# A change to a kernel

A Trainium2 kernel in Tile. Each change is traced through the code before it is run; then its result is given, and at the end why.

## The inputs

From the reference program:

~~~python
D_MODEL = 1024
BATCH = 1
SEQ = 128
DEPTH = 1
DEC_BATCH = 1
DEC_SEQ = 2048
PAST_LEN = 128
GRID_W = 64
MIX_WIDTH = D_MODEL
A_WIDTH = MIX_WIDTH // 2
B_WIDTH = MIX_WIDTH - A_WIDTH
HEAD_DIM = 64
A_HEADS = A_WIDTH // HEAD_DIM
DECAY_LORA = 64
ICLR_LORA = 64
IN_WIDTH = 4 * A_WIDTH + 4 * B_WIDTH
IN_SPLITS = tuple(int(s) for s in np.cumsum([A_WIDTH] * 4 + [B_WIDTH] * 3))
NORM_EPS = 1e-6
GN_EPS = 64e-5
kernel_name = "bidir_rwkv7_shortconv_hybrid_dit_step"
_drawn_inputs = setup_inputs
def setup_inputs(seed: int = 0) -> dict:
    key = jax.random.key(seed)
    ks = jax.random.split(key, 32)
    f32 = jnp.float32
    L = DEPTH
    def nrm(k, shape, s):
        return jax.random.normal(k, shape, f32) * s
    return {
        "x_prompt": nrm(ks[0], (BATCH, SEQ, D_MODEL), 1.0),
        "x_sample": nrm(ks[1], (DEC_BATCH, DEC_SEQ, D_MODEL), 1.0),
        "c": nrm(ks[2], (DEC_BATCH, D_MODEL), 1.0),
        "state_wkv": nrm(ks[3], (DEC_BATCH, DEPTH, 2, A_HEADS, HEAD_DIM, HEAD_DIM), 0.5),
        "c_ctx": nrm(ks[4], (D_MODEL,), 1.0),
        "w_ada": nrm(ks[5], (L, D_MODEL, 3 * D_MODEL), 0.5 * D_MODEL ** -0.5),
        "b_ada": nrm(ks[6], (L, 3 * D_MODEL), 0.02),
        "norm_g": 1.0 + nrm(ks[7], (L, D_MODEL), 0.02),
        "w_in": nrm(ks[8], (L, D_MODEL, IN_WIDTH), D_MODEL ** -0.5),
        "shift_mu": jax.random.uniform(ks[9], (L, 3, A_WIDTH), f32),
        "decay_w0": jax.random.uniform(ks[10], (L, 2, A_WIDTH), f32, -4.0, 1.0),
        "decay_down": nrm(ks[11], (L, 2, D_MODEL, DECAY_LORA), D_MODEL ** -0.5),
        "decay_up": nrm(ks[12], (L, 2, DECAY_LORA, A_WIDTH), 0.5 * DECAY_LORA ** -0.5),
        "iclr_bias": nrm(ks[13], (L, 2, A_WIDTH), 0.5),
        "iclr_down": nrm(ks[14], (L, 2, D_MODEL, ICLR_LORA), D_MODEL ** -0.5),
        "iclr_up": nrm(ks[15], (L, 2, ICLR_LORA, A_WIDTH), 0.5 * ICLR_LORA ** -0.5),
        "kk_scale": 0.85 + nrm(ks[16], (L, A_WIDTH), 0.05),
        "ka_scale": 1.0 + nrm(ks[17], (L, A_WIDTH), 0.05),
        "bonus_rk": nrm(ks[18], (L, A_WIDTH), 0.1),
        "gn_w": 1.0 + nrm(ks[19], (L, A_WIDTH), 0.02),
        "gn_b": nrm(ks[20], (L, A_WIDTH), 0.02),
        "conv_w": nrm(ks[21], (L, 3, B_WIDTH), 3.0 ** -0.5),
        "w_out": nrm(ks[22], (L, MIX_WIDTH, D_MODEL), MIX_WIDTH ** -0.5),
        "final_g": 1.0 + nrm(ks[23], (D_MODEL,), 0.02),
    }
def setup_inputs(seed=0):
    import zlib
    import numpy as np
    out = dict(_drawn_inputs(seed))
    spreads = {}
    factors = {'state_wkv': 8.0, 'gn_w': 8.0, 'gn_b': 8.0, 'final_g': 2.904}
    for name, (base, spread) in spreads.items():
        noise = np.random.default_rng([zlib.crc32(name.encode()), seed]).standard_normal(out[name].shape)
        drawn = base * np.exp(spread * noise) if base else spread * noise
        out[name] = __import__('jax').numpy.asarray(drawn.astype(out[name].dtype))
    for name, factor in factors.items():
        out[name] = (out[name] * factor).astype(out[name].dtype)
    return out
~~~

## The kernel

This version passes the check below. Parts that the changes do not touch are left out, as marked.

~~~python
import numpy as np
from contextlib import ExitStack
import concourse.bass as bass
from concourse import mybir
from concourse.masks import make_identity
F32 = mybir.dt.float32
F32R = mybir.dt.float32r
BF16 = mybir.dt.bfloat16
AF = mybir.ActivationFunctionType
ALU = mybir.AluOpType
PSUM = bass.MemoryType.PSUM
DRAM = bass.MemoryType.DRAM
NT = 2176
NCTX = 128
BLK = [(0, 384), (384, 384), (768, 384), (1152, 384), (1536, 384), (1920, 256)]
THIRD = [(0, 1), (2, 3), (4, 5)]
DEC = 0.6065306597126334
V_MU, V_W0, V_IB, V_KK, V_KA, V_RK, V_GW, V_GB, V_CW, V_NG, V_BSH, V_BSC, V_C, V_CC = (
    0, 12, 20, 28, 32, 36, 40, 44, 48, 60, 68, 76, 84, 92)
NV = 100
D_MU1, D_MUH, D_W0H, D_IBH, D_KA2, D_RKQ, D_GWH, D_GBH, D_CWH = 0, 12, 24, 32, 40, 44, 48, 52, 56
ND = 68
OPS = dict(al0=0, rh0=1, ka0=2, be0=3, be1=0, ka1=1, rh1=2, al1=3)
class Ctx:
    pass
class Pool:
    def __init__(self, K, name, side, bufs=1, space=None):
        kw = dict(space=space) if space else {}
        self.cm = K.tc.tile_pool(name=name, bufs=bufs, side=side, reuse_waits="tile", **kw)
        self.tile = self.cm.__enter__().tile
    def close(self):
        self.cm.__exit__(None, None, None)
def phase1(K):
    nc, tc, A, S = K.nc, K.tc, K.A, K.S
    V, G, P, T = nc.vector, nc.gpsimd, nc.scalar, nc.tensor
# ... lines 36 to 44 left out
    idt = cp.tile([128, 128], F32, name="idt")
    make_identity(nc, idt)
    vec = cp.tile([128, NV], F32, name="vec")
    nc.sync.dma_start(vec[:], A["vec"])
    ones = tp.tile([128, 128], F32, tag="pv", name="ones", bufs=1)
    nc.sync.dma_start(ones[:], A["cst"][:, 0:128])
    onr = cp.tile([128, 128], F32R, name="onr")
    V.tensor_copy(onr[:], ones[:])
    onf = cp.tile([128, 128], F32R, name="onf")
    V.tensor_scalar(onf[:], ones[:], 0.0, 1.0, ALU.mult, ALU.add)
    smask = ca.tile([128, 384], BF16, name="smask")
    eps = cp.tile([128, 1], F32, name="eps")
    V.memset(eps[:], 1e-6)
    nln2 = cp.tile([128, 1], F32, name="nln2")
    V.memset(nln2[:], -0.6931471805599453)
    dv = cp.tile([128, ND], F32, name="dv")
    def ts(o, i, s1, s2=None, o0=ALU.mult, o1=ALU.add, eng=V):
        if s2 is None:
            eng.tensor_scalar(o, i, s1, None, o0)
        else:
            eng.tensor_scalar(o, i, s1, s2, o0, o1)
# ... lines 66 to 73 left out
    def vcol(i):
        return vec[:, i:i + 1]
    def dcol(i):
        return dv[:, i:i + 1]
    def load_up():
        raw = ta_.tile([128, 2, 2, 512], F32, tag="x", name="upraw", bufs=1)
        for h in range(2):
            nc.sync.dma_start(raw[h * 64:h * 64 + 64], A["wup"].rearrange("n (d p) c -> p n d c", d=2))
        parts = ca.tile([128, 8, 512], F32R, tag="upx", name="ups")
        hi, lo = [parts[:, i:i + 4].rearrange("p (n d) c -> p n d c", d=2) for i in (0, 4)]
        for n in range(2):
            V.tensor_copy(hi[:, n], raw[:, n])
            V.tensor_tensor(lo[:, n], raw[:, n], hi[:, n].bitcast(F32), ALU.subtract)
            for d in range(2):
                up[n, d] = (hi[:, n, d], lo[:, n, d])
    kept = set()
    def load_w(cb):
        w = wp.tile([128, 2, 8, 128], F32R, tag="w", name=f"w{cb}_{K.u()}", bufs=4)
        if cb in kept:
            nc.sync.dma_start(w[:].bitcast(F32), S["wsp"][cb])
            return w
        raw = wp.tile([128, 8, 128], F32, tag="wr", name=f"wr{cb}_{K.u()}", bufs=2)
        nc.sync.dma_start(raw[:], A["win"][cb])
        P.copy(w[:, 0], raw[:])
        V.tensor_tensor(w[:, 1], raw[:], w[:, 0].bitcast(F32), ALU.subtract)
        nc.sync.dma_start(S["wsp"][cb], w[:].bitcast(F32))
        kept.add(cb)
        return w
    def run(gen):
        for _ in gen:
            pass
    def make_h(j, x):
        t0, n = BLK[j]
        xt, rt = x
        hh = (hr if j in (0, 3) else hl).tile([128, 2, 8, 384], F32R, tag="h", name=f"h{j}")
# ... lines 109 to 120 left out
    def dense(w, hh, n, nm):
        ps = pmm.tile([128, 384], F32, tag="mm", name=f"mm{nm}_{K.u()}")
        products(ps, w, hh, n, range(8))
        return ps
    def products(ps, w, hh, n, ks):
        for k in ks:
            T.matmul(ps[:, :n], w[:, 0, k], hh[:, 0, k, :n], start=k == 0, stop=False)
            T.matmul(ps[:, :n], w[:, 0, k], hh[:, 1, k, :n], start=False, stop=False)
            T.matmul(ps[:, :n], w[:, 1, k], hh[:, 0, k, :n], start=False, stop=k == 7)
    sc = cp.tile([128, 8, 2], F32, name="silu_c")
    th = tp.tile([128, 8, 2], F32, tag="silth", name="silth")
# ... lines 132 to 136 left out
    def load_x(j, pool=ta_, tag="x"):
        t0, n = BLK[j]
        xt = pool.tile([128, 8, 384], F32, tag=tag, name=f"x{j}")
        nc.sync.dma_start(xt[:, :, :n], A["xt"].rearrange("(k p) t -> p k t", p=128)[:, :, t0:t0 + n])
        return xt
    scp = cp.tile([128, 8, 32], F32, name="scp")
    G.memset(scp[:], 0.0)
    V.tensor_copy(scp[:, :, 0:2], sc[:])
    sel = cp.tile([128, 2], F32, name="sel")
    nc.sync.dma_start(sel[:], A["cst"][:, 512:514])
    def mod_rows(ps, wt, ks):
        for i, k in enumerate(ks):
            q = 32 * (k % 4)
            T.matmul(ps[q:q + 32, :], scp[:, k, :], wt[:, i, :], start=k < 4, stop=k >= 4)
    def parts_of(t_, n, nm, eng):
        hi = ta_.tile([128, 384], F32R, tag="hsh", name=f"hsh{nm}", bufs=1)
        lo = ta_.tile([128, 384], F32R, tag="vt", name=f"hsl{nm}", bufs=1)
        P.copy(hi[:, :n], t_[:, :n])
        eng.tensor_tensor(lo[:, :n], t_[:, :n], hi[:, :n].bitcast(F32), ALU.subtract)
        return hi, lo
    def part_sum(o, t_, n, nm, eng=G):
        hi, lo = parts_of(t_, n, nm, eng)
        ps = pax.tile([128, 384], F32, tag="ax", name=f"ps{nm}")
        T.matmul(ps[:, :n], o[:], hi[:, :n], start=True, stop=False)
        T.matmul(ps[:, :n], o[:], lo[:, :n], start=False, stop=True)
        return ps
    def norm(*a):
        run(norm_steps(*a))
        return xb[a[0]]
    def norm_steps(j, xt, eng=G):
        t0, n = BLK[j]
        acc = ta_.tile([128, 384], F32, tag="kk" if j == 1 else "nrm", name=f"ssq{j}", bufs=1)
        P.activation(acc[:, :n], xt[:, 0, :n], AF.Square)
        for k in range(1, 8):
            sq = ta_.tile([128, 384], F32, tag="t", name=f"sqx{j}_{k}", bufs=2)
# ... lines 172 to 181 left out
    hsl = [hr.tile([128, 8, 512], F32, tag="h", name="wadas0")]
    hsl += [hl.tile([128, 12, 512], F32, tag="h", name=f"wadas{i}") for i in range(1, 3)]
# ... lines 184 to 187 left out
    def first_products(ws, ks):
        n = BLK[0][1]
        if ks[0] == 0:
            psf.extend(pmm.tile([128, 384], F32, tag="mm", name=f"mmf{i}_{K.u()}") for i in range(len(ws)))
        for ps, w in zip(psf[-len(ws):], ws):
            products(ps, w, hs[0], n, ks)
    psm = {}
    for i, b in enumerate((0, 2, 1, 3)):
        pr = pmm.tile([128, 512], F32, tag="mm", name=f"psrow{b}")
# ... lines 197 to 207 left out
        rows = tp.tile([128, 512], F32, tag="pv", name=f"modrow{b}", bufs=1)
        V.tensor_copy(rows[:], pr[:])
        hf = b % 2
        if hf not in psm:
            psm[hf] = pax.tile([128, 8, 2], F32, tag="ax", name=f"psmod{hf}")
        for cb in range(4):
            T.matmul(psm[hf][:, b // 2 * 4 + cb, :], rows[:, cb * 128:(cb + 1) * 128], sel[:], start=True, stop=True)
        if b >= 2:
            gs = cp.tile([128, 4, 2], F32, name=f"gs{hf}")
            sh = cp.tile([128, 4, 2], F32, name=f"sh{hf}")
# ... lines 218 to 233 left out
    NRAW = 2
    rawl = [cp.tile([128, 6, 66], F32, name=f"rawl{i}") for i in range(NRAW)]
    rawc = [cp.tile([128, 130], F32, name=f"rawc{i}") for i in range(1)]
# ... lines 237 to 242 left out
    NPP = 1
    pp = [[ca.tile([128, 6, 65], F32, name=f"pp{d}_{i}") for i in range(NPP)] for d in range(2)]
# ... lines 245 to 247 left out
    carry = cp.tile([128, 2, 3, 64], F32, name="vcarry")
    cnt = dict(raw=0, rawc=0, pp=0)
    def rot(lst, key):
        i = cnt[key]
        cnt[key] = i + 1
        return lst[i % len(lst)]
    def lat_off(j):
        return 128 if j == 0 else 0
    def shifted(ps, j, mi, g, nm, bufs=2):
        t0, n = BLK[j]
        lo = lat_off(j)
        R = (n - lo) // 64
        rp = rot(rawl, "raw")
        P.copy(rp[:, :R, 1:65], ps[:, lo:n].rearrange("p (r c) -> p r c", c=64))
        q1 = tp.tile([128, 384], F32, tag="q1", name=f"q1{nm}_{K.u()}", bufs=2)
        P.activation(q1[:, :n], ps[:, :n], AF.Identity, scale=dcol(D_MU1 + mi * 4 + g))
        s = tp.tile([128, 384], F32, tag="sh", name=f"sh{nm}_{K.u()}", bufs=2)
# ... lines 265 to 269 left out
        o = ta_.tile([128, 384], F32, tag="or" if nm == "v" else f"o{nm}", name=f"o{nm}_{K.u()}", bufs=bufs)
        V.scalar_tensor_tensor(o[:, :n], s[:, :n], dcol(D_MUH + mi * 4 + g), q1[:, :n], ALU.mult, ALU.add)
        return o
    def spill(name, g, j, t_, nm):
        t0, n = BLK[j]
        dst = S[f"ops{name[2]}"][OPS[name]] if name in OPS else S[name]
        nc.sync.dma_start(dst[g * 128:(g + 1) * 128, t0:t0 + n], t_[:, :n])
    def mixA(g, j, ws, hh, lw, pre):
        t0, n = BLK[j]
        nch = n // 64
        tl = lambda tag, b=1: (tp if tag == "sg" else ta_).tile([128, 384], F32, tag=tag, name=f"{tag}_{g}_{j}_{K.u()}", bufs=b)
# ... lines 281 to 295 left out
        for d in range(2):
            cs = slice(g * 128, g * 128 + 128)
            def lup(which):
                ps = pmm.tile([128, 384], F32, tag="mm", name=f"up{which}_{K.u()}")
                hi, lo = up[which, d]
                x = lw[which * 2 + d]
                T.matmul(ps[:, :n], hi[:, cs], x[:, :n], start=True, stop=False)
                T.matmul(ps[:, :n], lo[:, cs], x[:, :n], start=False, stop=True)
                return ps
# ... lines 305 to 346 left out
    def gateA(g, j, ws, hh, bsum):
        t0, n = BLK[j]
        tl = lambda tag, b=1: (tp if tag == "sg" else ta_).tile([128, 384], F32, tag=tag, name=f"{tag}_{g}_{j}_{K.u()}", bufs=b)
        wv, wg = ws
        vS = shifted(dense(wv, hh, n, "v"), j, 2, g, "v", 1)
        psv = pax.tile([128, 3, 128], F32, tag="ax", name=f"psv{g}_{j}")
        for i in range(n // 128):
            T.transpose(psv[:, i, :], vS[:, i * 128:(i + 1) * 128], idt[:])
        vt = ta_.tile([128, 3, 128], F32, tag="vt", name=f"vt{g}_{j}", bufs=1)
# ... lines 356 to 360 left out
        mn = ta_.tile([128, 3, 2], F32, tag="vmean", name=f"vmean{g}_{j}", bufs=1)
        V.tensor_reduce(mn[:, :m], heads(psv), mybir.AxisListType.X, ALU.add)
        V.scalar_tensor_tensor(heads(vt), mn[:, :m].unsqueeze(3).broadcast_to((128, m, 2, 64)), -1.0 / 64, heads(psv), ALU.mult, ALU.add)
        nc.sync.dma_start(S["vt"][t0:t0 + n, g * 128:(g + 1) * 128].rearrange("(a p) c -> p a c", p=128), vt[:, :n // 128])
# ... lines 365 to 367 left out
        sg = tg
# ... lines 369 to 374 left out
    def convB(g, j, ws, hh):
        t0, n = BLK[j]
        lo = lat_off(j)
        R = (n - lo) // 64
# ... lines 379 to 381 left out
        ct = tp.tile([128, 384], F32, tag="q1", name=f"ct{g}_{j}", bufs=2)
# ... lines 383 to 385 left out
        def taps(o, prev, mid, nxt):
            ts(o, mid, cw[1])
            if prev is not None:
                V.scalar_tensor_tensor(o, prev, cw[0], o, ALU.mult, ALU.add)
            if nxt is not None:
                V.scalar_tensor_tensor(o, nxt, cw[2], o, ALU.mult, ALU.add)
        o = tp.tile([128, 7, 64], F32, tag="ob", name=f"ob{g}_{j}", bufs=2)
# ... lines 393 to 403 left out
        pv = tp.tile([128, 8, 64], F32, tag="pv", name=f"pv{g}_{j}", bufs=1)
# ... lines 405 to 421 left out
    def gateB(g, j, ws, hh, conv):
# ... lines 423 to 425 left out
        R = (n - lo) // 64
# ... lines 427 to 429 left out
        sg = tp.tile([128, 384], F32, tag="sg", name=f"sgb{g}_{j}", bufs=2)
# ... lines 431 to 433 left out
        bsv = tp.tile([128, 7, 64], F32, tag="pv", name=f"bsv{g}_{j}", bufs=1)
        dst = S["mixT"][512 + g * 128:640 + g * 128]
        if lo:
            V.tensor_tensor(oc, oc, sg[:, 0:128], ALU.mult)
            V.tensor_tensor(oc, oc, psb[:, 0:128], ALU.mult)
            nc.sync.dma_start(dst[:, 0:128], oc)
        V.tensor_tensor(bsv[:, 1:1 + R, :], r3(sg[:, lo:n]), r3(psb[:, lo:n]), ALU.mult)
        if g >= 2:
            cr = carry[:, g - 2, 2, :]
            if j:
                V.tensor_copy(bsv[:, 0, :], cr)
            if j < 5:
                V.tensor_copy(cr, bsv[:, R, :])
        V.tensor_tensor(o[:, :m, :], o[:, :m, :], bsv[:, 1 - back:1 - back + m, :], ALU.mult)
        tok = t0 + lo - 64 * back
        nc.sync.dma_start(dst[:, tok:tok + 64 * m], o[:, :m, :])
    def gate_rows():
        for b in range(2):
            pr = pmm.tile([128, 512], F32, tag="mm", name=f"psgr{b}")
            for k2 in range(4):
                wt = wp.tile([128, 2, 512], F32, tag="wr", name=f"wgate{b}{k2}", bufs=2)
                nc.sync.dma_start(wt[:], A["wada"][4 + b][:, k2 * 2:k2 * 2 + 2])
                mod_rows(pr, wt, (k2 * 2, k2 * 2 + 1))
                yield
            rows = tp.tile([128, 512], F32, tag="pv", name=f"gaterow{b}", bufs=1)
            P.copy(rows[:], pr[:])
            yield
            yield
            pg = pmm.tile([2, 512], F32, tag="mm", name=f"psgate{b}")
            T.matmul(pg[:], sel[:], rows[:], start=True, stop=True)
            gr = tp.tile([2, 512], F32, tag="pv", name=f"gate{b}", bufs=1)
            nc.sync.dma_start(gr[:], A["bgate"][:, b * 512:(b + 1) * 512].broadcast_to((2, 512)))
            V.tensor_tensor(gr[:], pg[:], gr[:], ALU.add)
            nc.sync.dma_start(S["gate"][:, b * 512:(b + 1) * 512], gr[:])
    up = {}
    def lora_down(j, wd, wi, pre):
        n = BLK[j][1]
        nm = j % 2
        lw = [ta_.tile([128, 384], F32R, tag=f"lw{i}_{nm}", name=f"lw{i}_{j}") for i in range(4)]
        for which, (w, fn) in enumerate(((wd, AF.Tanh), (wi, AF.Copy))):
            ps = pre[which] if pre else dense(w, hs[j], n, f"l{which}")
            f = tp.tile([128, 384], F32, tag="q1", name=f"lf{which}_{j}", bufs=2)
            P.activation(f[:, :n], ps[:, :n], fn)
            for d in range(2):
                a, b = slice(d * 64, d * 64 + 64), slice(64 - d * 64, 128 - d * 64)
                t_ = lw[which * 2 + d]
                V.tensor_copy(t_[a, :n], f[a, :n])
                V.tensor_tensor(t_[b, :n], f[a, :n], t_[a, :n].bitcast(F32), ALU.subtract)
        return lw
    def coming(j, j2):
        yield from norm_steps(j, load_x(j))
        yield from make_h(j, xb[j])
        yield from norm_steps(j2, load_x(j2))
    for t3, js in enumerate(THIRD):
        wd, wi = wlora if t3 == 0 else (load_w(32), load_w(33))
        lws, pre, conv, sums = {}, {}, {}, {}
        more = coming(*THIRD[t3 + 1]) if t3 < 2 else iter(())
        WA, WB = ((4, 0), (8, 12)), ((20, 24), (28, 16))
        early = gate_rows() if t3 == 0 else iter(())
        def prepare(j):
            if j not in hs:
                if t3 == 0:
                    pre[0] = psf[2:]
                    mraw = ta_.tile([128, 384], F32, tag="t", name="smaskraw", bufs=2)
                    nc.sync.dma_start(mraw[:], A["cst"][:, 128:512])
                    V.tensor_copy(smask[:], mraw[:])
                run(make_h(j, xb[j]))
            lws[j] = lora_down(j, wd, wi, psf[:2] if j == 0 else None)
        def turn(h, ga, gb):
            nonlocal more
            wa = [load_w(cb + ga) for cb in WA[h]] if t3 or ga or h else ws0
            first = t3 and not ga and not h
            wb = [load_w(cb + gb[0]) for cb in WB[gb[1]]] if gb and not first else []
            for j in js:
                if j not in lws:
                    prepare(j)
                if h == 0:
                    sums[j] = mixA(ga, j, wa, hs[j], lws[j], pre.pop(j, None))
                else:
                    gateA(ga, j, wa, hs[j], sums[j])
                if ga:
                    next(more, None)
                if wb:
                    partB(gb[0], j, gb[1], wb)
                next(early, None)
                if ga:
                    next(more, None)
                if ga == 3 and h and j == js[0] and t3 < 2:
                    run(more)
                    j2 = THIRD[t3 + 1][1]
                    more = make_h(j2, xb[j2])
            if first:
                wb = [load_w(cb + gb[0]) for cb in WB[gb[1]]]
                for j in js:
                    partB(gb[0], j, gb[1], wb)
        def partB(g, j, h, wb):
            if h == 0:
                conv[g, j] = convB(g, j, wb, hs[j])
            else:
                gateB(g, j, wb, hs[j], conv.pop((g, j)))
        if t3 == 0:
            prepare(js[0])
            prepare(js[1])
            load_up()
        for g in range(4):
            turn(0, g, (g, 0) if t3 < 2 else (g // 2, g % 2))
            turn(1, g, (g, 1) if t3 < 2 else None)
        run(more)
        if t3 == 2:
            for p in (pax, ta_, hr, ca):
                p.close()
            early = K.early()
            for g in (2, 3):
                for h in range(2):
                    wb = [load_w(cb + g) for cb in WB[h]]
                    for j in js:
                        partB(g, j, h, wb)
                        for _ in range(4):
                            next(early, None)
        for _ in early:
            pass
    for p in (pmm, tp, hl, wp, cp):
        p.close()
def layout(I):
    f = lambda n: np.asarray(I[n], np.float32)
    x = np.ascontiguousarray(np.concatenate([f("x_prompt")[0], f("x_sample")[0]], 0))
    xt = np.ascontiguousarray(x.T)
    w = f("w_in")[0]
    dn = [np.concatenate([f(n)[0, 0], f(n)[0, 1]], 1) for n in ("decay_down", "iclr_down")]
    w = np.concatenate([w] + dn, 1)
    win = np.ascontiguousarray(w.reshape(8, 128, 34, 128).transpose(2, 1, 0, 3))
    wup = np.stack([f("decay_up")[0].reshape(128, 512), f("iclr_up")[0].reshape(128, 512)])
    wada = np.ascontiguousarray(f("w_ada")[0].reshape(8, 128, 6, 512).transpose(2, 1, 0, 3))
    b = f("b_ada")[0]
    rows = [f("shift_mu")[0].reshape(-1), f("decay_w0")[0].reshape(-1), f("iclr_bias")[0].reshape(-1), f("kk_scale")[0],
            f("ka_scale")[0], f("bonus_rk")[0], f("gn_w")[0], f("gn_b")[0], f("conv_w")[0].reshape(-1), f("norm_g")[0],
            b[:1024], b[1024:2048], f("c")[0], f("c_ctx")]
    vec = np.ascontiguousarray(np.concatenate(rows).reshape(NV, 128).T)
    cst = np.zeros((128, 516), np.float32)
    cst[:64, :64] = 1
    cst[64:, 64:128] = 1
    for s in range(2):
        cst[s::32, 512 + s] = 1
        cst[np.arange(128) // 32 % 2 == s, 514 + s] = 1
    cst[:, 128:512] = (np.arange(384) % 64 != 0).astype(np.float32)
    return dict(x=x, xt=xt, win=win, wup=wup, wada=wada, vec=vec, cst=cst)
SCR = {}
for _d in range(2):
    SCR[f"ops{_d}"] = (4, 512, NT)
    SCR[f"pc{_d}"] = (512, 34)
SCR.update(vt=(NT, 512), sg=(512, NT), q=(512, NT), mixT=(1024, NT))
NST = 17
MORD = ("F", "GD", "", "Q")
ON_DVE = ""
LA = 3
NRR = 2
ORDER_END = ('LbbbL', 'UU', 'U', '', 'BBB', '', '', '', '')
ORDER = ('LbbbL', '', 'U', 'U', 'U', '', 'BBB', '', '')
def phase2(K):
    nc, tc, A, S = K.nc, K.tc, K.A, K.S
    V, G, P, T = nc.vector, nc.gpsimd, nc.scalar, nc.tensor
    D = nc.sync.dma_start
    MF, MG, ME = (0, 1), (0, 1), (2, 3)
    B = Ctx()
    O = Ctx()
    O.scaled = None
    def setup_first():
        O.r0 = Pool(K, "p2r0", "right")
        O.rI = Pool(K, "p2rI", "right")
        O.r1 = Pool(K, "p2r1", "right")
        O.pm = Pool(K, "p2m", "right", 2, PSUM)
        B.msk = O.r0.tile([128, 4, 128], F32, name="msk")
        B.mkg = O.r0.tile([128, 2, 128], F32, name="mkg")
        for i, j in enumerate((0, 2, 4, 5)):
            D(B.msk[:, i], A["msk"][:, j, 0:128])
        for i, j in enumerate((1, 3)):
            D(B.mkg[:, i], A["msk"][:, j, 64:192])
        B.I2 = O.r0.tile([128, 64], F32, name="I2")
        D(B.I2[:], A["i2"])
        B.idt = O.r0.tile([128, 128], F32, name="idt2")
        D(B.idt[:], A["idt"])
        B.hm = O.r0.tile([128, 2], F32, name="hm")
        D(B.hm[:], A["cst"][:, 514:516])
        B.slots = []
        for i in range(2):
            new_slot(O.r0)
        B.rr = ring(O.r1, NRR, [128, 5, 8, 64], "rr", presetR)
    def new_slot(pool):
        i = len(B.slots)
        B.slots.append([tuple(pool.tile([128, 8, w], F32, tag=f"{n}{i}{d}", name=f"{n}{i}{d}", bufs=1) for n, w in (("F", 128), ("GA", 128), ("Q", 64))) for d in range(2)])
    def spare(i, name, dt):
        tags = ["F10", "GA10", "F11", "GA11", "F00", "F01", "GA00", "GA01"]
        if i >= 8:
            return O.rI.tile([128, 1024], dt, tag="ab", name=name, bufs=2)
        return O.r0.tile([128, 1024], dt, tag=tags[i], name=name, bufs=1)
    def setup_rest():
        O.l0 = Pool(K, "p2l0", "left")
        O.l1 = Pool(K, "p2l1", "left")
        O.p2 = Pool(K, "p2s", "left", 2, PSUM)
        O.pS = Pool(K, "p2S", "left", 4, PSUM)
        O.r2 = Pool(K, "p2r2", "right")
        new_slot(O.r2)
        cp = O.l0
        vec = cp.tile([128, 4], F32, name="vec2")
        D(vec[:], A["vec"][:, V_GW:V_GW + 4])
        B.gwh = cp.tile([128, 4], F32, name="gwh")
        V.tensor_scalar(B.gwh[:], vec[:], 0.5, None, ALU.mult)
        B.geps = cp.tile([128, 1], F32, name="geps")
        V.memset(B.geps[:], 64e-5)
        B.pc = cp.tile([64, 2, 8, 34], F32, name="pc")
        for d in range(2):
            D(B.pc[:, d], S[f"pc{d}"].rearrange("(e c) n -> c e n", c=64))
        lt = ring(O.l1, 2, [128, 2, 8, 128], "stl", lambda t_: presetS(vl(t_)))
        rt = ring(O.l1, 2, [128, 2, 2, 8, 64], "str", presetS)
        B.lt, B.rt = lambda: vl(lt()), rt
        B.bu = O.l1.tile([128, 16, 32], F32, name="bu")
        B.zb = O.l1.tile([128, 2, 8, 64], F32, name="zb")
        zero(B.zb)
    def ring(pool, n, shape, name, init=None):
        l = [pool.tile(shape, F32, name=f"{name}{i}") for i in range(n)]
        if init:
            for t_ in l:
                init(t_)
        st = [0]
        def get():
            st[0] += 1
            return l[(st[0] - 1) % n]
        return get
    def copy(k, dst, src, negate=False):
        if negate:
            if k in ON_DVE:
                V.tensor_scalar(dst, src, -1.0, None, ALU.mult)
            else:
                P.activation(dst, src, AF.Copy, scale=-1.0)
        else:
            (V.tensor_copy if k in ON_DVE else P.copy)(dst, src)
    def zero(t_):
        G.memset(t_[:], 0.0)
    i2b = lambda n: B.I2[:].unsqueeze(1).broadcast_to((128, n, 64))
    def presetR(t_):
        V.tensor_copy(t_[:, 2], i2b(8))
    def vl(t_):
        return t_[:].rearrange("p h u (b t) -> p b h u t", b=2)
    def presetS(t_):
        for hd in range(2):
            V.tensor_copy(t_[0:64, 0, hd], B.I2[0:64].unsqueeze(1).broadcast_to((64, 8, 64)))
    def tl(shape, tag, b, pool=None, dt=F32):
        return (pool or O.l0).tile(shape, dt, tag=tag, name=f"{tag}_{K.u()}", bufs=b)
    stages = []
    for p in range(4):
        for b in range(4):
            stages.append([(0, [(p, 2 + 8 * b + u) for u in range(8)], b), (1, [(p, 2 + 8 * (3 - b) + u) for u in range(8)], 3 - b)])
    stages.insert(15, [(d, [(u // 2, u % 2) for u in range(8)], None) for d in range(2)])
    def load(dst, d, k, units, part):
        a, b = part.start, part.stop
        p, c0 = units[0]
        n = len(units)
        src = S[f"ops{d}"][k]
        if p == units[-1][0]:
            D(dst[part], src[p * 128 + a:p * 128 + b, c0 * 64:(c0 + n) * 64].rearrange("p (u t) -> p u t", t=64))
        else:
            src = src[p * 128:(p + n // 2) * 128, 0:128].rearrange("(g p) t -> p g t", p=128)[part]
            for u in range(2):
                D(dst[part].rearrange("p (g u) t -> p u g t", u=2)[:, u], src[:, :, u * 64:u * 64 + 64])
    def load_v(dst, units):
        if units[0][0] == units[-1][0]:
            p, c0 = units[0]
            D(dst.rearrange("t u h v -> t u (h v)"), S["vt"][c0 * 64:(c0 + 8) * 64, p * 128:(p + 1) * 128].rearrange("(u t) c -> t u c", t=64))
        else:
            for u in range(2):
                D(dst.rearrange("t (g u) h v -> t u g (h v)", u=2)[:, u], S["vt"][u * 64:u * 64 + 64, :].rearrange("t (g c) -> t g c", g=4))
    H0, H1, FULL = slice(0, 64), slice(64, 128), slice(0, 128)
    def rows64(i):
        return slice(i * 64, i * 64 + 64)
    def place(u, hd):
        return hd if u < 4 else 1 - hd
    def load_stk(t_, g, k, us):
        units = g.units[us]
        p, c0 = units[0]
        src = S[f"ops{g.d}"][k]
        n = 4 if p == units[-1][0] else 2
        for i in range(4 // n):
            dst = t_[0:64, 1, :, us.start + n * i:us.start + n * (i + 1)]
            x = src[(p + i) * 128:(p + i + 1) * 128, c0 * 64:(c0 + n) * 64]
            if t_ is g.rt:
                D(dst.rearrange("c h u t -> c h (u t)"), x.rearrange("(h c) t -> c h t", h=2))
            else:
                for hd in range(2):
                    D(dst[:, hd], x[hd * 64:hd * 64 + 64].rearrange("c (u t) -> c u t", t=64))
    def half(g, n):
        h = n if g.d == 0 else 1 - n
        return slice(h * 4, h * 4 + 4)
    def partL(s):
        st = Ctx()
        st.g = []
        for gi, (d, units, blk) in enumerate(stages[s]):
            g = Ctx()
            st.g.append(g)
            g.d, g.units, g.blk = d, units, blk
            g.rr = B.rr()
            if blk is None:
                for i, k in ((0, 0), (1, 1), (3, 2), (4, 3)):
                    load(g.rr[:, i], d, k, units, FULL)
            else:
                p, c0 = units[0]
                src = S[f"ops{d}"][:, p * 128:(p + 1) * 128, c0 * 64:(c0 + 8) * 64]
                for i, k in ((0, 0), (3, 2)):
                    D(g.rr[:, i:i + 2].rearrange("p k u t -> p k (u t)"), src[k:k + 2].rearrange("k p t -> p k t"))
        return st
    def partM(s, st):
        at = S["at"][s]
        for gi, g in enumerate(st.g):
# ... lines 746 to 749 left out
            def transposes():
                pq = O.pm.tile([128, 4, 128], F32, tag="m", name=f"psQ{s}_{gi}")
                for k in range(4):
                    T.transpose(pq[:, k, :], rr[:, 4, 2 * k:2 * k + 2, :].rearrange("p u t -> p (u t)"), B.idt[:])
                copy("q", g.Q, pq[:])
            def product(dst, w, x, mask, nm):
                ps = [O.pm.tile([128, 4, 128], F32, tag="m", name=f"ps{nm}{s}_{gi}_{m}") for m in range(2)]
                for i in range(4):
                    for m in range(2):
                        for hd in range(2):
                            u, r = m * 4 + i, rows64(hd)
                            T.matmul(ps[m][rows64(place(u, hd)), i, :].rearrange("p (a b) -> p a b", b=64), w[r, u, :], x[r, :, u, :], start=True, stop=True)
                for m in range(2):
                    V.tensor_tensor(dst[:, m * 4:m * 4 + 4, :], ps[m][:], mask.unsqueeze(1).broadcast_to((128, 4, 128)), ALU.mult)
            def blocks():
                dg = tl([128, 8, 32], "dg", 1, O.rI)
                P.activation(dg[:], g.GA[:, :, 64:96], AF.Identity, scale=B.hm[:, 0:1])
                V.scalar_tensor_tensor(dg[:], g.GA[:, :, 96:128], B.hm[:, 1:2], dg[:], ALU.mult, ALU.add)
                nc.scalar.dma_start(at[gi * 8:gi * 8 + 8].rearrange("u s b j i -> (s b j) u i"), dg[:])
            ops = dict(Q=transposes, F=lambda: product(g.F, rr[:, 0], rr[:, 2:4], B.msk[:, MF[d]], "F"),
                       G=lambda: product(g.GA, rr[:, 4], rr[:, 1::-1], B.mkg[:, MG[d]], "G"), D=blocks)
# ... lines 771 to 775 left out
        at = S["at"][s]
# ... lines 777 to 799 left out
    def first_states(g):
        for u, (p, c) in enumerate(g.units):
            if g.blk is None and c == g.d:
                G.memset(g.sv[0:64, u], 0.0)
            elif g.blk is not None and c == (2 if g.d == 0 else 33):
                D(g.sv[0:64, u], S["sti"][:, g.d, 2 * p:2 * p + 2, :])
    def center_states():
        x = O.rI.tile([64, 16, 64], F32, tag="ab", name="st0", bufs=2)
        D(x[:], A["st0"].rearrange("k d h v -> k (d h) v"))
        mn = O.rI.tile([64, 16], F32, tag="dgp", name="st0mean", bufs=1)
        V.tensor_reduce(mn[:], x[:], mybir.AxisListType.X, ALU.add)
        V.tensor_scalar(mn[:], mn[:], -1.0 / 64, None, ALU.mult)
        V.tensor_tensor(x[:], x[:], mn[:].unsqueeze(2).broadcast_to((64, 16, 64)), ALU.add)
        D(S["sti"].rearrange("k d h v -> k (d h) v"), x[:])
    def partW(s, st):
        for g in st.g:
            g.lt, g.rt = B.lt(), B.rt()
            g.fs, g.gs = (g.lt, g.rt) if g.d == 0 else (g.rt, g.lt)
            g.E = []
        for n in range(2):
            for g in st.g:
                us = half(g, n)
                load_stk(g.fs, g, 2, us)
                load_stk(g.gs, g, 1, us)
                for i in range(2):
                    copy("g", g.gs[64:128, 1, i, us], g.GA[rows64(place(us.start, i)), us, 0:64])
                    k = us.start // 2
                    copy("h", g.gs[64:128, 0, :, us.start + i:us.stop:2], g.Q[i * 64:i * 64 + 64, k:k + 2].rearrange("p k (h c) -> p h k c", h=2))
                if n == 0:
                    g.sv = tl([128, 8, 2, 64], "sv", 4)
                    load_v(g.sv[64:128], g.units)
                    first_states(g)
            if n == 0:
                st.zc = tl([128, 16, 32], "zc", 1, O.l1)
                for h in range(2):
                    D(st.zc[h:128:2], S["zt"][s][h].rearrange("u s b q i -> (s b q) u i"))
            yield
    def partU(s, st):
        st.zr = tl([128, 16, 32], "zr", 1, O.l1)
        r = V.transpose(st.zr[:].rearrange("p u i -> p (u i)"), st.zc[:].rearrange("p u i -> p (u i)"))
        if O.scaled is not None:
            tc.add_manual_dep(r.ins, O.scaled.name, mybir.DependencyInfo(mybir.DependencyClass.NoSync, mybir.DependencyReason.DATA), reason="order")
        yield
        pu = O.p2.tile([128, 16, 32], F32, tag="s", name=f"psU{s}")
# ... lines 844 to 850 left out
        pw = O.p2.tile([128, 16, 32], F32, tag="s", name=f"psW{s}")
        for u in range(16):
            for r0, r1 in rows:
                T.matmul(pw[r0, u, :], B.bu[r1, u, :], st.zc[r1, u, :], start=True, stop=True)
        zf = B.zb[:].rearrange("p d u c -> p (d u) c")
        for r0, r1 in rows:
            for r, c in ((r0, slice(0, 32)), (r1, slice(32, 64))):
                copy("z", zf[r, :, c], st.zc[r])
            copy("n", zf[r0, :, 32:64], pw[r0], True)
        yield
    ynew = {}
    held = {}
    pend = []
    def partB(s, st):
        for n in range(2):
            px = []
            for gi, g in enumerate(st.g):
                g.E.append(tl([128, 4, 2, 128], "E", 4))
                px.append(O.p2.tile([128, 4, 128], F32, tag="s", name=f"psX{s}_{gi}_{n}"))
            for i in range(4):
                for gi, g in enumerate(st.g):
                    u = half(g, n).start + i
                    for r in range(2):
                        T.matmul(px[gi][rows64(r if gi == 0 else 1 - r), i, :], B.zb[rows64(r), gi, u, :], g.F[rows64(r), u, :], start=True, stop=True)
            for gi, g in enumerate(st.g):
                us = half(g, n)
                for hd in range(2):
                    r = place(us.start, hd)
                    copy("x" if hd else "y", g.fs[64:128, :, hd, us], px[gi][rows64(r if gi == 0 else 1 - r)].rearrange("p u (b t) -> p b u t", b=2), True)
            yield
            for h2 in range(2):
                for gi, g in enumerate(st.g):
                    us = half(g, n)
                    k = (h2 if g.d == 0 else 1 - h2) * 2
                    pe = O.p2.tile([128, 2, 2, 128], F32, tag="s", name=f"psE{s}_{gi}_{n}{h2}")
                    for i in range(2):
                        for hd in range(2):
                            T.matmul(pe[:, i, hd, :].rearrange("p (b t) -> p b t", b=2), g.lt[:, :, hd, us.start + k + i].rearrange("p b t -> p (b t)"), g.rt[:, :, hd, us.start + k + i], start=True, stop=True)
                    V.tensor_tensor(g.E[n][:, k:k + 2].rearrange("p a b c -> p (a b) c"), pe[:].rearrange("p a b c -> p (a b) c"),
                                    B.msk[:, ME[g.d]].unsqueeze(1).broadcast_to((128, 4, 128)), ALU.mult)
                yield
    def partS(s, st, nxt):
        sp = {}
        for i in range(8):
            for gi, g in enumerate(st.g):
                d = g.d
                ctx = g.blk is None
                u = i % 4 * 2 + i // 4 if ctx else i
                u = u if d == 0 else 7 - u
                p, c = g.units[u]
                lastc = c == ((1 if d == 0 else 0) if ctx else (33 if d == 0 else 2))
                sv = g.sv
                n, k = (u // 4 if d == 0 else 1 - u // 4), u % 4
                m, q = (u % 2, u // 2) if ctx else (u // 4, u % 4)
                if i == 0 and not ctx and gi in held:
                    G.tensor_copy(sv[0:64, u], held.pop(gi)[:])
                if i % 4 == 0:
                    sp[gi] = O.pS.tile([128, 4, 2, 64], F32, tag="S", name=f"psS{s}_{gi}_{i}")
                for hd in range(2):
                    T.matmul(sp[gi][:, q, hd, :], g.E[n][:, k, hd, :], sv[:, u, hd, :], start=True, stop=True)
                if not (lastc and not ctx):
                    if ctx and lastc:
                        so = tl([64, 2, 64], "so", 2)
                        dst = so[:]
                    elif (not ctx) and i == 7:
                        if nxt.g[gi].blk is None:
                            held[gi] = tl([64, 2, 64], "held", 2)
                            dst = held[gi][:]
                        else:
                            dst = nxt.g[gi].sv[0:64, 0 if d == 0 else 7]
                    else:
                        dst = sv[0:64, u + (1 if d == 0 else -1)]
                    r = V.tensor_tensor(dst, sp[gi][0:64, q], B.pc[0:64, d, 2 * p:2 * p + 2, c:c + 1].broadcast_to((64, 2, 64)), ALU.mult)
                    O.scaled = r.ins
                    if ctx and lastc:
                        D(S["nst"][:, d, 2 * p:2 * p + 2, :], so[:])
                if i % 4 == 3:
                    outputs(g.units[0][0], g.blk, m, sp[gi])
            yield
    def outputs(p, blk, m, ps):
        y, there = ynew.setdefault((p, blk), (None, []))
        if y is None:
            y = tl([128, 4, 128], "y", 5)
            ynew[p, blk] = y, there
        r = slice(m * 64, m * 64 + 64)
        src = ps[64:128].rearrange("p q h v -> p q (h v)")
        if m in there:
            V.tensor_tensor(y[r], src, y[r], ALU.add)
        else:
            copy("o", y[r], src)
        there.append(m)
        if len(there) == 4:
            ynew.pop((p, blk))
            pend.append(finish(p, blk, y))
    def finish(p, blk, y):
        t0 = NCTX + 512 * blk if blk is not None else 0
        sg = tl([128, 512], "sg", 1)
        if blk is None:
            parts = [(pp_, slice(pp_ * 128, pp_ * 128 + 128)) for pp_ in range(4)]
        else:
            parts = [(p, slice(0, 512))]
        def fetch(nm, t_):
            if blk is None:
                D(t_[:].rearrange("p (g t) -> p g t", t=128), S[nm][:, 0:128].rearrange("(g p) t -> p g t", p=128))
            else:
                D(t_[:], S[nm][p * 128:(p + 1) * 128, t0:t0 + 512])
        fetch("sg", sg)
        heads = lambda x: x.rearrange("p q (h v) -> p (q h) v", h=2)
        per_head = lambda x: x[:].unsqueeze(2).broadcast_to((128, 8, 64))
        if blk is None:
            mn = tl([128, 8], "ymn", 1)
            V.tensor_reduce(mn[:], heads(y[:]), mybir.AxisListType.X, ALU.add)
            V.scalar_tensor_tensor(heads(y[:]), per_head(mn), -1.0 / 64, heads(y[:]), ALU.mult, ALU.add)
        w = tl([128, 4, 128], "w", 1)
        P.activation(w[:], y[:], AF.Square)
        yield
        ss = tl([128, 8], "yss", 2)
        V.tensor_reduce(ss[:], heads(w[:]), mybir.AxisListType.X, ALU.add)
        P.activation(ss[:], ss[:], AF.Sqrt, bias=B.geps[:], scale=1.0 / 64)
        yield
        V.reciprocal(ss[:], ss[:])
        V.tensor_tensor(heads(y[:]), heads(y[:]), per_head(ss), ALU.mult)
        q = tl([128, 512], "w", 1)
        fetch("q", q)
        yield
        pt = O.p2.tile([128, 512], F32, tag="s", name=f"psT{K.u()}")
        for i in range(4):
            if blk is None:
                dst = pt[:, i * 128:i * 128 + 128]
            else:
                dst = pt[:].rearrange("p (m q t) -> p m q t", m=2, q=4)[:, :, i]
            T.transpose(dst, y[:, i], B.idt[:])
        o = tl([128, 512], "yo", 1)
        for g_, cs in parts:
            V.scalar_tensor_tensor(o[:, cs], pt[:, cs], B.gwh[:, g_:g_ + 1], sg[:, cs], ALU.mult, ALU.mult)
        yield
        V.tensor_tensor(o[:], o[:], q[:], ALU.add)
        if blk is None:
            D(S["mixT"][0:512, 0:128].rearrange("(g p) t -> p g t", p=128), o[:].rearrange("p (g t) -> p g t", t=128))
        else:
            D(S["mixT"][p * 128:(p + 1) * 128, t0:t0 + 512], o[:])
        K.mixed[blk] = K.mixed.get(blk, 0) + 1
        yield
    sts = {}
    K.mixed = {}
    def first(s):
        sts[s] = partL(s)
        yield from partM(s, sts[s])
        partI(s, sts[s])
    def early():
        setup_first()
        center_states()
        for s in range(2):
            yield from first(s)
    def main():
        setup_rest()
        run = lambda gen: [None for _ in gen]
        W = partW(0, sts[0])
        next(W)
        run(first(2))
        sts[LA] = partL(LA)
        run(partU(0, sts[0]))
        bb = partB(0, sts[0])
        next(W)
        for _ in range(3):
            next(bb)
        tail = iter(())
        for s in range(NST):
            st = sts.pop(s)
            more = s + 1 < NST
            W = partW(s + 1, sts[s + 1]) if more else iter(())
            uu = partU(s + 1, sts[s + 1]) if more else iter(())
            own, bb = bb, partB(s + 1, sts[s + 1]) if more else iter(())
            gens = dict(L=W, b=own, U=uu, B=bb)
            def emit(k):
                for c in (ORDER if s < NST - 2 else ORDER_END)[k]:
                    next(gens[c], None)
            if s < NST - 1:
                emit(0)
            else:
                run(own)
            todo = [pend.pop(0) for _ in range(len(pend) if s > NST - 4 else min(1, len(pend)))]
            if s == NST - 3:
                O.pm.close()
                O.r2.close()
                O.r1.close()
                K.weights()
                tail = K.ahead()
            if s == NST - 1:
                O.l1.close()
                run(tail)
                tail = K.tail()
            if s >= NST - 2:
                for f in todo:
                    run(f)
            m = partM(s + LA, sts[s + LA]) if s + LA < NST else iter(())
            for i, _ in enumerate(partS(s, st, sts.get(s + 1))):
                for _ in range((2, 2, 2, 1, 1, 0, 0, 0)[i]):
                    next(m, None)
                next(tail, None)
                if s < NST - 1:
                    emit(i + 1)
                for f in todo[:1] if s < NST - 3 else todo:
                    next(f, None)
            for f in todo:
                run(f)
            run(m)
            if s + LA + 1 < NST:
                sts[s + LA + 1] = partL(s + LA + 1)
            if s + LA < NST:
                partI(s + LA, sts[s + LA])
        for f in pend:
            for _ in f:
                pass
        for p in (O.pS, O.p2):
            p.close()
        K.rest(tail)
        for p in (O.l0, O.rI, O.r0):
            p.close()
    K.early, K.main, K.spare = early, main, spare
def layout2(I):
    f = lambda n: np.asarray(I[n], np.float32)
    st0 = np.ascontiguousarray(f("state_wkv")[0, 0].transpose(3, 0, 1, 2))
    r = np.arange(64)
    one = np.ones((64, 64), np.float32)
    m = np.ones((128, 6, 192), np.float32)
    row, col = r[:, None], r[None, :]
    for i, c in enumerate([col < row, col >= row, col <= row, col > row]):
        b = np.concatenate([one, c.astype(np.float32)], 1)
        m[:64, i, :128], m[64:, i, :128] = b, b
    for i, c in ((4, col >= row), (5, col <= row)):
        m[:64, i] = 1
        m[64:, i, :128] = np.concatenate([one, c.astype(np.float32)], 1)
    i2 = np.concatenate([np.eye(64, dtype=np.float32)] * 2, 0)
    return dict(st0=st0, msk=m, i2=i2, idt=np.eye(128, dtype=np.float32))
SCR2 = dict(at=(NST, 16, 2, 2, 32, 32), zt=(NST, 2, 16, 2, 2, 16, 32), nst=(64, 2, 8, 64), sti=(64, 2, 8, 64))
def phase3(K):
    nc, tc, A, S = K.nc, K.tc, K.A, K.S
    V, G, P, T = nc.vector, nc.gpsimd, nc.scalar, nc.tensor
    D = nc.sync.dma_start
    O = Ctx()
    wk = {}
    CONV, ATT = (4, 5, 6, 7), (0, 1, 2, 3)
    TILES = [5, 6, 7, 8, 9, 10, 11, 12, 0, 13, 14, 15, 16, 1, 2, 3, 4]
    AHEAD = TILES[:3]
    z0 = {}
    def load_k(k, hi, lo, eng):
        raw = O.r.tile([128, 1024], F32, tag="raw", name=f"woraw{k}", bufs=2)
        D(raw[:], A["wout"][k * 128:(k + 1) * 128, :])
        P.copy(hi[:], raw[:])
        eng.tensor_tensor(lo[:], raw[:], hi[:].bitcast(F32), ALU.subtract)
        wk[k] = (hi, lo)
    def load_m(pool, i, ks, b):
        t0 = i * 128
        a = "c" if ks is CONV else "a"
        mx = O.r.tile([128, 4, 128], F32, tag="raw", name=f"mx{a}{i}", bufs=2)
        D(mx[:], S["mixT"].rearrange("(k p) t -> p k t", p=128)[:, ks[0]:ks[0] + 4, t0:t0 + 128])
        mh = pool.tile([128, 4, 128], F32R, tag=f"mh{a}", name=f"mh{a}{i}", bufs=b)
        ml = pool.tile([128, 4, 128], F32R, tag=f"ml{a}", name=f"ml{a}{i}", bufs=b)
        P.copy(mh[:], mx[:])
        V.tensor_tensor(ml[:], mx[:], mh[:].bitcast(F32), ALU.subtract)
        return mh, ml
    def products(ps, ms, cs, ks, start, stop):
        mh, ml = ms
        for n, k in enumerate(ks):
            hi, lo = wk[k]
            T.matmul(ps[:], mh[:, n], hi[:, cs], start=start and n == 0, stop=False)
            T.matmul(ps[:], mh[:, n], lo[:, cs], start=False, stop=False)
            T.matmul(ps[:], ml[:, n], hi[:, cs], start=False, stop=stop and n == 3)
    HALF = [slice(0, 512), slice(512, 1024)]
    def weights():
        O.r = Pool(K, "p3r", "right")
        O.pr = Pool(K, "p3pr", "right", 2, PSUM)
        O.pu = O.pr
        for k in CONV:
            load_k(k, *[O.r.tile([128, 1024], F32R, name=f"wo{a}{k}") for a in "hl"], V)
        z0[AHEAD[0]] = O.r.tile([128, 1024], F32, name="z0_0")
    def ahead():
        for i in AHEAD:
            ms = load_m(O.r, i, CONV, 1)
            if i not in z0:
                z0[i] = K.spare(5 + len(z0), f"z0_{i}", F32)
            for h in range(2):
                ps = O.pr.tile([128, 512], F32, tag="u", name=f"psa{i}_{h}")
                products(ps, ms, HALF[h], CONV, True, True)
                P.copy(z0[i][:, HALF[h]], ps[:])
                yield
    def tail():
        O.l = Pool(K, "p3l", "left")
        for k in ATT:
            load_k(k, *[K.spare((8, 9, 4, 5, 0, 1, 2, 3)[k * 2 + n], f"wo{a}{k}", F32R) for n, a in enumerate("hl")], G)
        gb = O.l.tile([128, 2, 1024], F32, name="gb")
        for s in range(2):
            D(gb[:, s], S["gate"][s:s + 1, :].broadcast_to((128, 1024)))
        fg = O.l.tile([128, 1024], F32, name="fg")
        D(fg[:], A["fg"].broadcast_to((128, 1024)))
        eps = O.l.tile([128, 1], F32, name="eps3")
        V.memset(eps[:], 1e-6)
        yield
        def tl(shape, tag, i, dt=F32, b=2):
            return O.l.tile(shape, dt, tag=tag, name=f"{tag}{i}", bufs=b)
        for i in TILES:
            t0 = i * 128
            mc = load_m(O.r, i, CONV, 1) if i not in z0 else None
            assert K.mixed[(i - 1) // 4 if i else None] == (4 if i else 1)
            ma = load_m(O.l, i, ATT, 2)
            xt = tl([128, 1024], "x3", i)
            D(xt[:], A["x"][t0:t0 + 128, :])
            z = tl([128, 1024], "z", i)
            s = 1 if i == 0 else 0
            ss = tl([128, 2], "ss", i)
            sq = tl([128, 512], "sq", i, b=1)
            last = i == TILES[-1]
            for n, cs in enumerate(HALF):
                ps = O.pu.tile([128, 512], F32, tag="u", name=f"psu{i}_{cs.start}")
# ... lines 1166 to 1182 left out
    def rest(gen):
        O.pl = Pool(K, "p3pl", "left", 6, PSUM)
        O.pu = O.pl
        for _ in gen:
            pass
        for p in (O.pl, O.pr, O.l, O.r):
            p.close()
    K.weights, K.ahead, K.tail, K.rest = weights, ahead, tail, rest
def layout3(I):
    f = lambda n: np.asarray(I[n], np.float32)
    return dict(wout=np.ascontiguousarray(f("w_out")[0]), bgate=np.ascontiguousarray(f("b_ada")[:, 2048:]),
                fg=np.ascontiguousarray(f("final_g")[None]))
def build(nc, tc, A, outs):
    K = Ctx()
    K.nc, K.tc, K.A = nc, tc, A
    n = [0]
    def u():
        n[0] += 1
        return n[0]
# ... lines 1202 to 1211 left out
def kernel(**inputs):
# ... lines 1213 to 1215 left out
    L = {**layout(inputs), **layout2(inputs), **layout3(inputs)}
    nc = _bacc.Bacc("TRN2", target_bir_lowering=False, num_devices=1)
    arrays = {f"in_{k}": v for k, v in L.items()}
    A = {k: nc.dram_tensor(f"in_{k}", v.shape, F32, kind="ExternalInput").ap() for k, v in L.items()}
    outs = {"y": nc.dram_tensor("out_y", (NT, 1024), F32, kind="ExternalOutput").ap(),
            "nst": nc.dram_tensor("out_nst", (64, 2, 8, 64), F32, kind="ExternalOutput").ap()}
# ... lines 1222 to 1227 left out
~~~

## The check

Each version is built for the chip and then run in the instruction-level simulator with its race detector on. The run must end, and the outputs must be finite and agree with the reference within bounds. A version can fail by a data race, a semaphore race, a deadlock, NaN or inf, wrong values, a read of memory that it has not written, or a refusal by the build. The simulator fills memory that was never written with NaN and refuses most reads of bytes that still belong to an earlier tile. Tile gives a tile its slot at its first write; tiles of one tag take their slots in the order in which the code first writes them, while other ready work may be reordered; a deadlock over slots is found when the kernel is built.

## Change 1, to the kernel above

~~~diff
--- before.py
+++ after.py
@@ -1003,6 +1003,9 @@
         for s in range(2):
             yield from first(s)
     def main():
+        with tc.manual_schedule(engines={mybir.EngineType.PE}):
+            main_()
+    def main_():
         setup_rest()
         run = lambda gen: [None for _ in gen]
         W = partW(0, sts[0])
~~~

### Trace

1. The diff has one hunk. The old body of `main` is renamed `main_`, and a new `main` calls it inside `with tc.manual_schedule(engines={mybir.EngineType.PE}):`. No tile, tag, `bufs`, shape, index or operand changes. It touches the order of TensorE instructions from `partU`, `partB`, `partM`, `partS`, `finish` and the phase 3 generators. The PSUM tags involved are "m" (2 slots), "s" (2), "S" (4) and "u" (2, later 6).

2. Names. `K.main` still receives `main`. `main_` is defined in the same scope before any call, and `tc`, `mybir` are in scope. The Trainium skill does not say what `manual_schedule` does. The name is taken at face value: TensorE issues in traced order while Tile keeps dependencies and slots. Pools opened before the block (`O.pm`, `O.r1`) are closed inside it; pool calls keep their order.

3. Can traced order deadlock over slots? That needs a matmul whose slot is held by a tile with a reader traced later, which itself waits on a later matmul. The tags "S", "s", "m" and "E" are followed below.

4. Tag "S", 4 slots. `if i % 4 == 0: sp[gi] = O.pS.tile(...)` gives two tiles at i=0 and two at i=4. `outputs` reads them at i=3 and i=7. Stage s+1 at i=0 reuses the slots of stage s at i=0, read at i=3 of stage s, so every release is traced earlier.

5. Tag "s", 2 slots. `partB` takes two `px` tiles, and their `copy("x"...)` reads come before the `yield`. Each `pe` is read by its `V.tensor_tensor` at once, and `pw` is read by `copy("n", ...)` before its `yield`. `pt` is read by `scalar_tensor_tensor` before its `yield`. The lines between `pu` and `pw` are left out. On the printed lines no "s" tile stays live across a yield.

6. Tag "m", 2 slots. `product` takes both, with both mask multiplies traced directly after; `transposes` copies `pq` at once. The driver lines of `partM` and all of the `partI` body are left out.

7. Tag "E", 4 slots, on which `partS` matmuls wait. Before the loop `bb` advances three times and writes two n=0 tiles. At s=0 `'LbbbL'` runs three `b` steps: two more tiles, four live. `'BBB'` at emit(6), after i=5, asks two slots for stage 1. n=0 tiles serve u<4 for d=0 and u≥4 for d=1, both at i=0..3, so they were released earlier in the trace. The n=1 tiles of stage s+1 come after i=7 of stage s.

8. The context stage 15 is the suspicious one: `u = i % 4 * 2 + i // 4` gives u = 0,2,4,6,1,3,5,7, so E[0] is read up to i=5 (u=3; for d=1 u=4, n=0). s=15 equals NST−2 and uses `ORDER_END`, with `'BBB'` at emit(4), after i=3. Would the E writes of stage 16 wait on matmuls at i=4,5 queued behind `pe` matmuls? The four `pe` tiles have two slots: the third `pe` matmul would wait on the E write, which waits on i=5.

9. Does `'BBB'` reach that code? `gens` has `B=bb`, reassigned in the same trip to `partB(16, ...)`, so it does. Three steps run: `px`, then h2=0 and h2=1. Live E tiles are stage 15's four, since its `own` finished at emit(0). The first `pe` product writes `g.E[0]` of stage 16, a fifth tile of `tl([128, 4, 2, 128], "E", 4)`.

10. Which stage 15 tile can free first? For d=0, i=4 reads u=1 and i=5 reads u=3, both E[0]; i=6,7 read E[1]. For d=1, u = 7,5,3,1,6,4,2,0, with n = 1−u//4: i=4,5 read E[0], i=6,7 read E[1]. No E tile is released before the matmuls of i=5.

11. The cycle. `pe` (h2=0, gi=0) and (h2=0, gi=1) hold both "s" slots, each released only by its E write. Those writes wait for E slots, hence for i=5 matmuls. The `pe` matmuls of h2=1 need an "s" slot and are traced before i=4. With free ordering TensorE runs i=4,5 first, which explains the passing version; in fixed order it stands at the h2=1 matmul for ever.

12. Other places. At s=16 `more` is false and `bb` is empty. "sv" has 4 slots for two stages, enough on the printed lines. For races, the Trainium skill, "TensorE: Matmul & The Clock Gate", states that matmuls start and finish in program order; row-tile pairs keep their separate tiles. Values do not depend on the schedule.

13. The slot cycle at s=15 is certain if TensorE keeps traced order, and a slot deadlock is found at build, ahead of any run fault. The forecast is a deadlock.

Verdict before the run: it deadlocks (chance of passing: 14 in 100).

### Result

The version deadlocked.

~~~text
DeadlockException: Deadlock detected!
Tile woh2_17496 (needed by I-17500, InstTensorCopy from kernel.py::1103) is waiting for a slot of tag 'F10' of pool 'p2r0' (bufs=1); all of that tag's slots are held by F10_9272.
Tile sg_1465_18023 (needed by I-18024, InstDMACopy from kernel.py::956) is waiting for a slot of tag 'sg' of pool 'p2l0' (bufs=1); all of that tag's slots are held by sg_1458_17445.
Tile woh3_17502 (needed by I-17506, InstTensorCopy from kernel.py::1103) is waiting for a slot of tag 'F11' of pool 'p2r0' (bufs=1); all of that tag's slots are held by F11_9275.
Tile mxa5_17521 (needed by I-17522, InstDMACopy from kernel.py::1110) is waiting for a slot of tag 'raw' of pool 'p3r' (bufs=2); all of that tag's slots are held by woraw2_17498, woraw3_17504.
Tile E_1446_17304 (needed by I-17333, InstTensorTensor from kernel.py::889) is waiting for a slot of tag 'E' of pool 'p2l0' (bufs=4); all of that tag's slots are held by E_1423_17012, E_1424_17014, E_1430_17097, E_1431_17099.
Tile psE16_0_01_17340 (needed by I-17341, InstMatmult from kernel.py::888) is waiting for a slot of tag 's' of pool 'p2s' (bufs=2); all of that tag's slots are held by psE16_0_00_17328, psE16_1_00_17334.
If the tiles on a line above must be live at the same time, raise bufs= for their tag or give some of them another tag.
  line 1225, in kernel: with _tile.TileContext(nc, schedule_with_timeline_sim=True) as tc:
~~~

## Trying a fix

Steps 8 to 11 found it: E_1446 waits for E_1423, E_1424, E_1430, E_1431; psE16_0_01 for psE16_0_00 and psE16_1_00. ORDER_END must put 'BBB' after i=5, where both context E[0] tiles retire. A larger E tag would cost SBUF.

~~~diff
--- before.py
+++ after.py
@@ -588,5 +588,5 @@
 LA = 3
 NRR = 2
-ORDER_END = ('LbbbL', 'UU', 'U', '', 'BBB', '', '', '', '')
+ORDER_END = ('LbbbL', 'UU', 'U', '', '', '', 'BBB', '', '')
 ORDER = ('LbbbL', '', 'U', 'U', 'U', '', 'BBB', '', '')
 def phase2(K):
~~~

At s=15 the i=5 matmuls now precede the psE16 matmuls, so two E slots can free without a later TensorE instruction. `run(own)` at s=16 asks for the other two after i=7. No space changes, and ORDER already has 'BBB' at this index. The F10, raw and sg waits should clear behind it. Left-out phase 3 and partM lines could still hide a second PSUM cycle, but the message names none. Chance of passing: 85 in 100.

The patched version passed the check.

The run confirms that the build no longer deadlocks over slots and that the check's outputs are right; the patched version was not run on a chip. The patch cures the fault for the check and keeps all of `main_` under `manual_schedule`. It gives up only the placing of `'BBB'` before the matmuls of i=4 and i=5 at s=15. The "must" of the try is too strong: on the printed lines only the third `B` step, whose `pe` matmuls need an "s" slot that an E write has to free, has to be traced after i=5. The matmuls of the first two steps wait for no new E tile. The doubt about `partM` and phase 3 rested on left-out lines; the pass shows no slot deadlock there.

## Why change 1 failed

The rule that decides the case comes from the check's slot rule and the pinned TensorE order: the matmuls that release a slot must be traced before any matmul that depends on the slot's next tile. Before the change, the scheduler's freedom to issue the matmuls of i=4 and i=5 first protected these lines. The Trainium skill, "TensorE: Matmul & The Clock Gate", states that matmuls start and complete in program order.

On a chip. The build stops while the instructions are being ordered, so no program exists and nothing reaches a chip.

The trace in hindsight. The forecast was right. Step 11 decided it, on steps 8 to 10, which hold on recount. Step 5 holds on the printed lines, for `px`, `pe`, `pw` and `pt`; `pu` rested on left-out lines. Step 3 is false where it requires a reader traced later: the stuck matmul of psE16_0_01 needs a slot of psE16_0_00 or psE16_1_00, whose readers, the E writes, are traced before it. It is enough that those readers wait on a matmul traced later. Step 12 is false where it says that "row-tile pairs keep their separate tiles": in `product` the matmuls of `hd` 0 and 1 contract partitions 0 to 63 and 64 to 127 and write the two partition halves of one tile `ps[m]`. The change leaves that as it was, and the forecast does not rest on it. Step 2 guessed the meaning of `manual_schedule`; the results fit that guess. Step 6 rested on left-out lines; the patched version's pass shows no "m" slot deadlock at build.

To carry over. When TensorE is pinned to traced order, check each tag whose slots are all live at a request: the matmuls that release a slot must be traced before any matmul that depends on the new tile. Recount this for stages with a different unit order or interleaving table.
